# A change to a kernel

A Trainium2 kernel in Tile for eight cores. Each change is traced through the code before it is run; then its result is given, and at the end why.

## The inputs

From the reference program:

~~~python
D_MODEL = 1024
BATCH = 1
SEQ = 1024
DEPTH = 2
N_MIXERS = 2
EXPAND = 2
E = EXPAND * D_MODEL
A_HEADS = 4
A_DH = E // A_HEADS
A_CONV = 4
QKV_BLOCK = 4
CHUNK = 64
B_CONV = 3
PLE_DIM = 256
N_A = (DEPTH + 1) // 2
N_B = DEPTH // 2
ALPHA = (2.0 * DEPTH) ** 0.25
BETA = (8.0 * DEPTH) ** -0.25
LN_EPS = 1e-5
GN_EPS = 1e-6
kernel_name = "hybrid_mlstm_shortconv_deepnorm"
_drawn_inputs = setup_float32
def setup_float32(seed: int = 0) -> dict:
    key = jax.random.key(0)
    ks = jax.random.split(key, 24)
    nrm = jax.random.normal
    f32 = jnp.float32
    return {
        "x": nrm(ks[0], (BATCH, SEQ, D_MODEL), f32),
        "p": nrm(ks[1], (DEPTH, BATCH, SEQ, PLE_DIM), f32),
        "a_w_in": nrm(ks[2], (N_A, D_MODEL, 3 * E + 2 * A_HEADS), f32) * D_MODEL ** -0.5,
        "a_conv_w": nrm(ks[3], (N_A, A_CONV, E), f32) * A_CONV ** -0.5,
        "a_conv_b": 0.01 * nrm(ks[4], (N_A, E), f32),
        "a_w_q": nrm(ks[5], (N_A, E // QKV_BLOCK, QKV_BLOCK, QKV_BLOCK), f32) * QKV_BLOCK ** -0.5,
        "a_w_k": nrm(ks[6], (N_A, E // QKV_BLOCK, QKV_BLOCK, QKV_BLOCK), f32) * QKV_BLOCK ** -0.5,
        "a_w_v": nrm(ks[7], (N_A, E // QKV_BLOCK, QKV_BLOCK, QKV_BLOCK), f32) * QKV_BLOCK ** -0.5,
        "a_b_i": 0.1 * nrm(ks[8], (N_A, A_HEADS), f32),
        "a_b_f": jnp.linspace(3.0, 6.0, A_HEADS, dtype=f32)[None, :] + 0.1 * nrm(ks[9], (N_A, A_HEADS), f32),
        "a_gn_w": 1.0 + 0.02 * nrm(ks[10], (N_A, E), f32),
        "a_skip": 1.0 + 0.02 * nrm(ks[11], (N_A, E), f32),
        "a_w_out": nrm(ks[12], (N_A, E, D_MODEL), f32) * (E ** -0.5) * BETA,
        "b_w_in": nrm(ks[13], (N_B, D_MODEL, 4 * E), f32) * D_MODEL ** -0.5,
        "b_conv_w": nrm(ks[14], (N_B, B_CONV, E), f32) * B_CONV ** -0.5,
        "b_w_out": nrm(ks[15], (N_B, E, D_MODEL), f32) * (E ** -0.5) * BETA,
        "ln_g": 1.0 + 0.02 * nrm(ks[16], (DEPTH, D_MODEL), f32),
        "ln_b": 0.02 * nrm(ks[17], (DEPTH, D_MODEL), f32),
        "ple_w": nrm(ks[18], (DEPTH, PLE_DIM, D_MODEL), f32) * PLE_DIM ** -0.5,
        "ple_gate_w": nrm(ks[19], (DEPTH, D_MODEL, D_MODEL), f32) * D_MODEL ** -0.5,
    }
def setup_float32(seed=0):
    import zlib
    import numpy as np
    out = dict(_drawn_inputs(seed))
    spreads = {}
    factors = {'a_conv_b': 8.0, 'a_b_i': 64.0, 'a_gn_w': 47.093, 'a_skip': 43.168}
    for name, (base, spread) in spreads.items():
        noise = np.random.default_rng([zlib.crc32(name.encode()), seed]).standard_normal(out[name].shape)
        drawn = base * np.exp(spread * noise) if base else spread * noise
        out[name] = __import__('jax').numpy.asarray(drawn.astype(out[name].dtype))
    for name, factor in factors.items():
        out[name] = (out[name] * factor).astype(out[name].dtype)
    return out
def setup_inputs():
    return {k: jnp.asarray(v).astype(jnp.bfloat16) for k, v in setup_float32(0).items()}
~~~

## The kernel

This version passes the check below. Parts that the changes do not touch are left out, as marked.

~~~python
import contextlib
from concourse import bass, mybir
from concourse.kernels.custom_comms.operand import DstId, remote_transfer
from concourse.libnrt import (
    PhysicalAddress,
    get_dma_mask_from_physical,
    logical_to_physical_core_id,
)
from concourse.masks import make_identity
BF = mybir.dt.bfloat16
F32 = mybir.dt.float32
ALU = mybir.AluOpType
ACT = mybir.ActivationFunctionType
ALPHA = 4.0 ** 0.25
LN_EPS = 1e-5
GN_EPS = 1e-6
PAD = 4
def input_shard_spec():
    return {}
def kernel(tc, ins, outs):
    nc = tc.nc
    SP = nc.sync
    P = 128
# ... lines 24 to 28 left out
    vpid = nc.vector.partition_id()
    vpar = vpid % 2
    with contextlib.ExitStack() as st:
        W = st.enter_context(tc.tile_pool(name="W", bufs=1, side="left"))
        PS = st.enter_context(tc.tile_pool(name="PS", bufs=8, space=bass.MemoryType.PSUM))
        def bank(name):
            return PS.tile([P, 512], F32, name=name, tag="bank")
        def bank16(name):
            return PS.tile([P, 1024], BF, name=name, tag="bank")
        st.enter_context(tc.manual_schedule())
        vpid2 = (vpid // 2) * 2 + 1 - vpid % 2
        V_, S_, G_ = nc.vector, nc.scalar, nc.gpsimd
        mm = nc.tensor.matmul
        yall = W.tile([P, 8, 4, 64], BF, name="yall")
        halo = W.tile([P, 9, 32], BF, name="halo")
        rx = W.tile([P, 8192], BF, name="rx")
        xm_o = rx[:, 0 : 2 * (PAD + 1024)].rearrange("p (c t) -> p c t", c=2)
        xc_o = rx[:, 4096 : 4096 + 2048].rearrange("p (c t) -> p c t", c=2)
        ident = W.tile([P, P], BF, name="ident")
        identf = W.tile([P, P], F32, name="identf")
        rows = W.tile([P, P], BF, name="rows")
        rows2 = W.tile([P, P], BF, name="rows2")
        pen2 = W.tile([P, 2, 64], F32, name="pen2")
        vec2 = W.tile([P, P], F32, name="vec2")
        vall = W.tile([P, 7, 16], F32, name="vall")
        wsel = W.tile([P, 3, 4, 4], BF, name="wsel")
# ... lines 55 to 60 stand in the diff
        o1024 = W.tile([P, P], BF, name="o1024")
        tri = W.tile([P, P], F32, name="tri")
        bdm = W.tile([P, 32, 4], BF, name="bdm")
        vecs = W.tile([P, 7, 4], F32, name="vecs")
        gnh = W.tile([P, 4], F32, name="gnh")
        lng2 = W.tile([P, 2, 8, 64], BF, name="lng2")
        lnb2 = W.tile([P, 2, 8, 64], BF, name="lnb2")
        xoT = W.tile([P, 8, P], BF, name="xoT")
        pTt = W.tile([P, 2, 2, P], BF, name="pTt")
        pleA = W.tile([P, 8, P], BF, name="pleA")
        pleB = W.tile([P, 8, P], BF, name="pleB")
        w_pl = W.tile([P, 2, 2, 1024], BF, name="w_pl")
        w_outA = W.tile([P, 16, 1024], BF, name="w_outA", tag="wo", bufs=1)
        w_gA = W.tile([P, 8, 1024], BF, name="w_gA", tag="wg", bufs=1)
        stX = contextlib.ExitStack()
        stL = contextlib.ExitStack()
        stE = contextlib.ExitStack()
        E = stE.enter_context(tc.tile_pool(name="E", bufs=1, side="right"))
        xT = E.tile([P, 8, 1024], BF, name="xT")
        xTo = E.tile([P, 8, 8, 64], BF, name="xTo")
        w_xm = E.tile([P, 8, 256], BF, name="w_xm")
# ... lines 82 to 88 stand in the diff
        xr = x_in.rearrange("(b p) d -> p b d", p=P)
        for b0, b1 in ((0, 1), (1, 2), (2, 4)):
            SP.dma_start(out=xn[:, b0:b1, :], in_=xr[:, b0:b1, :])
        SP.dma_start(out=w_xm[:], in_=a_w[:, :, bass.ds(spid * 256, 256)])
        for b0, b1 in ((4, 6), (6, 8)):
            SP.dma_start(out=xn[:, b0:b1, :], in_=xr[:, b0:b1, :])
        SP.dma_start(out=w_g[:, :, 0:1], in_=a_w[:, :, bass.ds(sh + 6144, 1)])
        SP.dma_start(out=w_g[:, :, 1:2], in_=a_w[:, :, bass.ds(sh + 6148, 1)])
        for w_t, base in ((w_z, 4096), (w_o, 2048)):
            SP.dma_start(out=w_t[:, :, 0:256], in_=a_w[:, :, bass.ds(spid * 256 + base, 256)])
# ... lines 99 to 105 stand in the diff
        AQ.dma_start(out=rows[64:80, :], in_=flatv("a_conv_b"))
        AQ.dma_start(out=rows[80:96, :], in_=flatv("a_gn_w"))
        AQ.dma_start(out=rows[96:112, :], in_=flatv("a_skip"))
        for j, nm in ((0, "a_w_q"), (1, "a_w_k"), (2, "a_w_v")):
# ... lines 110 to 117 stand in the diff
        V_.memset(rows2[:], 0.0)
        V_.memset(pen2[:], 0.0)
        G_.affine_select(out=tri[:], in_=onesf[:], pattern=[[1, P]], compare_op=ALU.is_ge,
                         fill=0.0, base=0, channel_multiplier=-1)
        make_identity(nc, identf[:])
        G_.affine_select(out=bdm[:], in_=bdm[:], pattern=[[-4, 32], [0, 4]], compare_op=ALU.is_ge,
                         fill=0.0, base=0, channel_multiplier=1)
        G_.affine_select(out=bdm[:], in_=bdm[:], pattern=[[4, 32], [0, 4]], compare_op=ALU.is_ge,
                         fill=0.0, base=3, channel_multiplier=-1)
        G_.affine_select(out=pen2[:], in_=pen2[:], pattern=[[64, 2], [1, 64]], compare_op=ALU.is_ge,
                         fill=1e30, base=0, channel_multiplier=-1)
        AQ.dma_start(out=gb[:, 0:1], in_=ins["a_b_i"][0, bass.ds(gpid // 2, 1)].partition_broadcast(P))
        AQ.dma_start(out=gb[:, 1:2], in_=ins["a_b_f"][0, bass.ds(gpid // 2, 1)].partition_broadcast(P))
        AQ.dma_start(out=pn[:], in_=p_in[:, 0, bass.ds(gpid * 128, 128), :].rearrange("l t d -> t l d"))
# ... lines 132 to 144 stand in the diff
        def transposes(b):
            pt = bank16("pt")
            for k in range(8):
                nc.tensor.transpose(pt[:, k * P : (k + 1) * P], xn[:, b, k * P : (k + 1) * P], ident[:])
            dst = xT[:, :, b * P : (b + 1) * P]
            src = pt[:].rearrange("p (k t) -> p k t", k=8)
            if b % 2:
# ... lines 152 to 180 stand in the diff
        V_.tensor_copy(vecs[:, :, 0:2], vall[:, :, bass.ds(vpid * 2, 2)])
        V_.tensor_copy(vecs[:, :, 2:4], vall[:, :, bass.ds(vpid2 * 2, 2)])
        cw = lambda c, t: vecs[:, t, c : c + 1]
# ... lines 184 to 205 stand in the diff
        ig = L.tile([P, 8], F32, name="ig")
        fg = L.tile([P, 8], F32, name="fg")
        V_.tensor_scalar_add(ig[:], pgv[:, 0, :], gbf[:, 0:1])
        V_.tensor_scalar_add(fg[:], pgv[:, 1, :], gbf[:, 1:2])
        na = L.tile([P, 8], F32, name="na")
        V_.scalar_tensor_tensor(out=na[:], in0=fg[:], scalar=-1.0, in1=fg[:], op0=ALU.mult, op1=ALU.min)
        ex = L.tile([P, 8], F32, name="ex")
        S_.activation(ex[:], na[:], ACT.Exp)
# ... lines 214 to 243 stand in the diff
        def proj_own(w_t, c):
            pp = bank("poz")
            for k in range(8):
                mm(pp[:], lhsT=w_t[:, k, c * P : (c + 1) * P],
                   rhs=xTo[:, k, :, :].rearrange("p m r -> p (m r)"), start=k == 0, stop=k == 7)
            return pp
        def proj_z(c):
            S_.activation(zs[:, c, :], proj_own(w_z, c)[:], ACT.Silu)
        def proj_o(c):
            to = L.tile([P, 512], BF, name="to", bufs=2)
            S_.activation(to[:], proj_own(w_o, c)[:], ACT.Tanh, scale=0.5)
# ... lines 255 to 260 stand in the diff
        mm(pA[:, 0:8], lhsT=onesf[:], rhs=lfp[:], start=False, stop=True)
        Ac = L.tile([P, 8], F32, name="Ac")
        V_.tensor_copy(Ac[:], pA[:, 0:8])
# ... lines 264 to 286 stand in the diff
        nc.tensor.transpose(pT[0:8, P : 2 * P], Ac[:], identf[:])
        bT = L.tile([8, 2, P], F32, name="bT")
        V_.tensor_copy(bT[:], pT[0:8, 0 : 2 * P].rearrange("p (q t) -> p q t", q=2))
# ... lines 290 to 301 stand in the diff
        V_.tensor_copy(bm[:], pq[0:1, 0:8])
        pmx = L.tile([1, 8], F32, name="pmx")
        V_.memset(pmx[:], 0.0)
        V_.tensor_tensor_scan(out=pmx[:, 1:8], data0=bm[:, 0:7], data1=bm[:, 0:7], initial=0.0,
                              op0=ALU.max, op1=ALU.max)
        pm = bank("pm")
        for c in range(4):
# ... lines 309 to 314 stand in the diff
        V_.tensor_copy(pmT[:], pq2[0:8, 0:1])
        Mr = L.tile([8, 3, P], BF, name="Mr")
        mf = L.tile([8, P], F32, name="mf")
        V_.tensor_scalar_max(Mr[:, 0, :], cm[:], pmT[:])
# ... lines 319 to 322 left out
        V_.tensor_copy(MMo[:], Mr[:].rearrange("p q (u r) -> p q u r", u=2)[:, :, bass.ds(vpar, 1), :])
        proj_o(0)
        Mb = L.tile([P, 8, 64], F32, name="Mb")
        Mbm = L.tile([P, 8, 64], F32, name="Mbm", tag="f32b", bufs=1)
        encm = L.tile([P, 8, 64], F32, name="encm")
        for hb in range(2):
            pb = bank("pb")
            for m in range(4):
                sl_ = ident[0:8, 4 * hb + m : 4 * hb + m + 1].to_broadcast([8, P])
                mm(pb[:, m * P : (m + 1) * P], lhsT=sl_, rhs=MMo[:, 0:2, :].rearrange("p q r -> p (q r)"),
                   start=True, stop=False, skip_group_check=True)
                mm(pb[:, m * P + 64 : (m + 1) * P], lhsT=sl_, rhs=MMo[:, 2, :], start=False, stop=True,
                   skip_group_check=True)
            pbv = pb[:].rearrange("p (m q r) -> p m q r", m=4, q=2)
            sl = slice(4 * hb, 4 * hb + 4)
            V_.tensor_copy(Mb[:, sl, :], pbv[:, :, 0, :])
            S_.activation(encm[:, sl, :], pbv[:, :, 1, :], ACT.Exp, scale=-1.0)
        V_.tensor_tensor(out=Mbm[:], in0=Mb[:], in1=pen2[:, bass.ds(vpar, 1), :].to_broadcast([P, 8, 64]), op=ALU.add)
        spans = [[], []]
        tot = [0, 0]
        for hf in range(2):
            for i in range(4 * hf + 4):
                n = (4 * hf + 4 - max(i, 4 * hf)) * 64
                spans[hf].append((tot[hf], n))
                tot[hf] += n
        Dh = [L.tile([P, tot[hf]], BF, name=f"D{hf}") for hf in range(2)]
        for hf in range(2):
            for i, (o, n) in enumerate(spans[hf]):
                m0 = max(i, 4 * hf)
                bia = bg_[:, i : i + 1]
                if i >= 4 * hf:
                    S_.activation(Dh[hf][:, o : o + 64], Mbm[:, i, :], ACT.Exp, bias=bia, scale=-1.0)
                    o, n, m0 = o + 64, n - 64, m0 + 1
# ... lines 356 to 387 stand in the diff
        xcf = xco[:].rearrange("p c m r -> p c (m r)")
        proj_o(3)
        V_.tensor_copy(xoT[:], xT[:, :, bass.ds(vpid * 128, 128)])
        stE.close()
        C = st.enter_context(tc.tile_pool(name="C", bufs=1, side="right", reuse_waits="tile"))
        order = []
        for gi in range(4):
            order += [("cg", gi), ("hx", gi)]
        for gi in range(4):
            order += [("z", gi), ("bg", gi)]
# ... lines 398 to 400 left out
        def load_chunk(i, pool, tag, bufs, gate=None):
            key = order[i]
            t = pool.tile([P, 8, 512], BF, name="ch", tag=tag, bufs=bufs)
            if gate is not None:
                V_.tensor_copy(t[0:1, 0, 0:1], gate)
            c0 = col0[key[0]] + key[1] * 512
            SP.dma_start(out=t[:], in_=b_w[:, :, c0 : c0 + 512])
# ... lines 408 to 411 left out
        for c in range(4):
            pp = bank("pqp")
            mm(pp[:], lhsT=Mq[:, c, :], rhs=xcf[:, c, :], start=True, stop=True)
            if c % 2:
                V_.tensor_copy(qp[:, c, :], pp[:])
            else:
                S_.copy(qp[:, c, :], pp[:])
        y = L.tile([P, 8, 4, 64], BF, name="y", tag="bfb", bufs=1)
        ev = encm[:].rearrange("p m r -> p (m r)")
        def scores(hf):
            for i, (o, n) in enumerate(spans[hf]):
                pp = bank("psc")
                t0 = max(i, 4 * hf) * 64
                for c in range(4):
                    mm(pp[:, 0:n], lhsT=xcs(c)[:, i * P : (i + 1) * P], rhs=qp[:, c, t0 : t0 + n],
                       start=c == 0, stop=c == 3)
                V_.tensor_mul(Dh[hf][:, o : o + n], pp[:, 0:n], Dh[hf][:, o : o + n])
# ... lines 429 to 442 left out
        def numerator(hf):
# ... lines 444 to 446 left out
            for c2 in range(2):
                pp = bank("pnum")
                for c in range(2):
                    av(hf, pp, 256 * c, lambda i: V[:, i, (2 * c2 + c) * P : (2 * c2 + c + 1) * P], c == 0)
                pv = pp[:].rearrange("p (c t) -> p c t", c=2)
                S_.activation(sq[:, 2 * c2 : 2 * c2 + 2, :], pv, ACT.Square)
                V_.tensor_mul(t2[:, 2 * c2 : 2 * c2 + 2, :], pv, G[:, 2 * c2 : 2 * c2 + 2, hs])
            return sq, t2
        def variance(hf, sq, dde):
            pvar = bank("pvar")
            for c in range(4):
                mm(pvar[:, 0:256], lhsT=o512[:], rhs=sq[:, c, :], start=c == 0, stop=c == 3)
            rs = L.tile([P, 256], F32, name="rs", bufs=1)
            V_.tensor_add(rs[:], pvar[:, 0:256], dde[:])
            rsb = L.tile([P, 256], BF, name="rsb", bufs=2)
            S_.activation(rsb[:], rs[:], ACT.Abs_reciprocal_sqrt)
            return rsb
        def finish_y(hf, t2, rsb):
            V_.tensor_mul(t2[:], t2[:], rsb[:].unsqueeze(1).to_broadcast([P, 4, 256]))
# ... lines 466 to 470 left out
        for c in range(4):
            V_.scalar_tensor_tensor(out=X[:, c, :], in0=xcf[:, c, :], scalar=skp(c), in1=zs[:, c, :],
                                    op0=ALU.mult, op1=ALU.mult)
# ... lines 474 to 479 left out
        pt = bank16("ptp")
        nc.tensor.transpose(pt[:, 512 : 512 + P], rows2[:], ident[:])
        for l in range(2):
            for k in range(2):
                nc.tensor.transpose(pt[:, (2 * l + k) * P : (2 * l + k + 1) * P], pn[:, l, k * P : (k + 1) * P], ident[:])
        S_.copy(pTt[:], pt[:, 0:512].rearrange("p (l k t) -> p l k t", l=2, k=2))
        V_.tensor_copy(vec2[:], pt[:, 512 : 512 + P])
        rsb1 = variance(1, sq1, dde1)
        finish_y(1, t21, rsb1)
        inc = cc.remote_dma_broadcast_einops(
# ... lines 490 to 496 stand in the diff
                    for k in range(2):
# ... lines 498 to 503 stand in the diff
        T = st.enter_context(tc.tile_pool(name="T", bufs=1, side="left", reuse_waits="tile"))
        load_chunk(4, C, "ch", NC1, gate=yall[0:1, 0, 0, 0:1])
        NC2 = 4
        for i in range(5, 5 + NC2):
            load_chunk(i, T, "ch2", NC2)
        def late_chunks(i0, i1):
            for i in range(i0, i1):
                load_chunk(i, *((C, "ch", NC1) if i < 14 else (T, "ch2", NC2)))
        def flat(t):
            return t.rearrange("p d t -> p (d t)")
        hv = lambda t, u: t[:, :, 64 * u : 64 * u + 64]
        def out_a(u, pacc, kts):
            for kt in kts:
                h, half, c2 = kt // 4, (kt // 2) % 2, kt % 2
                q = (half if u == 0 else 1 - half) * 2 + c2
                for d in range(8):
                    mm(pacc[:, d * 64 : d * 64 + 64], lhsT=w_outA[:, kt, d * P : (d + 1) * P],
                       rhs=yall[:, 2 * h + u, q, :], start=kt == 0 and d == 0, stop=kt == 15, skip_group_check=True)
        class Norm:
            def __init__(self, l, u, pacc, xres, dst):
                self.l, self.u, self.dst = l, u, dst
                self.r = T.tile([P, 8, 64], BF, name="ln_r", bufs=2)
                self.s2 = T.tile([P, 8, 64], BF, name="ln_s", bufs=2)
                V_.scalar_tensor_tensor(out=self.r[:], in0=hv(xres, u), scalar=ALPHA,
                                        in1=pacc[:].rearrange("p (d t) -> p d t", d=8), op0=ALU.mult, op1=ALU.add)
                S_.activation(self.s2[:], self.r[:], ACT.Square)
            def stats(self):
                self.pst = bank("pst")
                for j, src in ((0, self.r), (1, self.s2)):
                    for d in range(8):
                        mm(self.pst[:, 64 * j : 64 * j + 64], lhsT=o1024[:], rhs=src[:, d, :], start=d == 0, stop=d == 7)
            def apply(self):
# ... lines 536 to 551 stand in the diff
            for d in range(8):
                for k in range(8):
# ... lines 554 to 564 stand in the diff
        out_a(0, pac0, range(16))
        n0 = Norm(0, 0, pac0, xoT, x1)
        out_a(1, pac1, range(8))
        n0.stats()
        n0.apply()
        out_a(1, pac1, range(8, 16))
        w_outB = W.tile([P, 16, 1024], BF, name="w_outB", tag="wo", bufs=1)
        def load_out_b(q):
            SP.dma_start(out=w_outB[:, 4 * q : 4 * q + 4, :], in_=wob[:, 4 * q : 4 * q + 4, :])
# ... lines 574 to 583 stand in the diff
                for k in range(8):
                    mm(pp[:, d * P + t0 : d * P + t1], lhsT=ch[:, k, d * P : (d + 1) * P],
                       rhs=x2[:, k, t0:t1], start=k == 0, stop=k == 7)
        g = T.tile([P, 16, 2 + P], BF, name="g")
        u_ = T.tile([P, 16, P], BF, name="u_")
# ... lines 589 to 595 stand in the diff
                    chunk_mm(("cg", 0), pc, t0, t0 + 64)
                    chunk_mm(("hx", 0), ph, t0, t0 + 64)
            else:
                pc, ph = bank("pb_c"), bank("pb_h")
                chunk_mm(("cg", gi), pc, 0, P)
# ... lines 601 to 651 stand in the diff
                    mm(pacc[:, d * 64 : d * 64 + 64], lhsT=w_outB[:, kt, d * P : (d + 1) * P],
                       rhs=bz[:, kt, 64 * u : 64 * u + 64], start=kt == 0 and d == 0, stop=kt == 15,
                       skip_group_check=True)
        x3 = T.tile([P, 8, P], BF, name="x3")
# ... lines 656 to 670 stand in the diff
                base = arm.logical - lg
                phys = lambda r: logical_to_physical_core_id(base + r, arm.node_id_4, trn_type="TRN2")
                root = phys(0)
                pa = PhysicalAddress.from_phys(root)
                cc.remote_dma_fused([remote_transfer(
                    dst_ids=[DstId(rid=pa.rid, pnc=pa.pnc)],
                    dma_engine_mask=get_dma_mask_from_physical(arm.pa.phys, root), remote_sem=sem.sem,
                    src=ob[us, :], dst=fin[us, lg, :])])
                if lg == 0:
                    n = sum(bin(get_dma_mask_from_physical(phys(r), root)).count("1") for r in range(8))
# ... lines 681 to 696 stand in the diff
~~~

## The check

Each version is built for the chip and then run in the instruction-level simulator with its race detector on. The run must end, and the outputs must be finite and agree with the reference within bounds. A version can fail by a data race, a semaphore race, a deadlock, NaN or inf, wrong values, a read of memory that it has not written, or a refusal by the build. The simulator fills memory that was never written with NaN and refuses most reads of bytes that still belong to an earlier tile. Tile gives a tile its slot at its first write; tiles of one tag take their slots in the order in which the code first writes them, while other ready work may be reordered; a deadlock over slots is found when the kernel is built. The race detector takes semaphore waits and drains, with what follows from them, as order. Queue order serves between TensorE's matmuls and transposes, except in the row-tile case below; on another engine it does not order a compute instruction's write after an earlier compute instruction's read, whatever the distance. It also counts as data races, when nothing orders them, two engines on one PSUM bank and 32-partition quadrant, reads included; two matmuls from different row tiles of one tiling mode into one bank and quadrant; and two Pool instructions in which different Q7 cores both read or both write the same 16 partitions, the cores being counted from each operand's start partition. A wait on an engine's compute instruction covers its earlier compute instructions. Most reads of SBUF or PSUM bytes last written under another tensor's name are refused, padding included.

## Change 1, to the kernel above

~~~diff
--- before.py
+++ after.py
@@ -55,6 +55,7 @@
         wraw = W.tile([P, 3, 4, 4], BF, name="wraw")
         gb = W.tile([P, 2], BF, name="gb")
         pn = W.tile([P, 2, 256], BF, name="pn")
+        epst = W.tile([P, 1], F32, name="epst")
         onesf = W.tile([P, P], F32, name="onesf")
         ones = W.tile([P, P], BF, name="ones")
         o512 = W.tile([P, P], BF, name="o512")
@@ -82,7 +83,7 @@
         w_g = E.tile([P, 8, 2], BF, name="w_g")
         w_o = E.tile([P, 8, 512], BF, name="w_o")
         w_z = E.tile([P, 8, 512], BF, name="w_z")
-        Xp = stX.enter_context(tc.tile_pool(name="Xp", bufs=1, side="left"))
+        Xp = stX.enter_context(tc.tile_pool(name="Xp", bufs=1, side="right"))
         xn = Xp.tile([P, 8, 1024], BF, name="xn")
         spid2 = (spid // 2) * 2 + 1 - spid % 2
         sh = spid // 2
@@ -99,7 +100,12 @@
             SP.dma_start(out=w_t[:, :, 256:512], in_=a_w[:, :, bass.ds(spid2 * 256 + base, 256)])
         AQ = nc.gpsimd
         gpid = nc.gpsimd.partition_id()
+        gpar = gpid % 2
+        V_.memset(ones[:], 1.0)
         V_.memset(rows[:], 0.0)
+        pw = bank("warm")
+        for i in range(20):
+            mm(pw[:, 0:P], lhsT=ones[:], rhs=ones[:], start=True, stop=True)
         make_identity(nc, ident[:])
         flatv = lambda nm: ins[nm].rearrange("u (c p) -> (u c) p", p=P)
         AQ.dma_start(out=rows[0:64, :], in_=ins["a_conv_w"][0].rearrange("t (c p) -> (t c) p", p=P))
@@ -110,8 +116,10 @@
             src = ins[nm][0].rearrange("(c g) i o -> (g i) c o", g=32)
             AQ.dma_start(out=wraw[:, j], in_=src[:, bass.ds((gpid // 2) * 4, 4), :])
         V_.memset(bdm[:], 1.0)
+        V_.memset(epst[:], LN_EPS)
+        V_.memset(rx[:, 2 * (PAD + 1024) : 4096], 0.0)
+        V_.memset(rx[:, 6144:8192], 0.0)
         V_.memset(onesf[:], 1.0)
-        V_.memset(ones[:], 1.0)
         V_.memset(o512[:], 1.0 / 512)
         V_.memset(o1024[:], 1.0 / 1024)
         V_.memset(halo[:, 0:1, :], 0.0)
@@ -132,13 +140,10 @@
         AQ.dma_start(out=rows2[0:16, :], in_=flatv("ln_g"))
         AQ.dma_start(out=rows2[16:32, :], in_=flatv("ln_b"))
         AQ.dma_start(out=rows2[32:80, :], in_=ins["b_conv_w"][0].rearrange("t (c p) -> (t c) p", p=P))
-        G_.memset(rx[:, 2 * (PAD + 1024) : 4096], 0.0)
-        G_.memset(rx[:, 6144:8192], 0.0)
         gwa = ins["ple_gate_w"].rearrange("l (k p) n -> l p k n", p=P)
         woa = ins["a_w_out"][0].rearrange("(k p) n -> p k n", p=P)
         wob = ins["b_w_out"][0].rearrange("(k p) n -> p k n", p=P)
         SP.dma_start(out=w_pl[:], in_=ins["ple_w"].rearrange("l (k p) n -> p l k n", p=P))
-        SP.dma_start(out=w_gA[:, 0:4, :], in_=gwa[0][:, 0:4, :])
         cc = st.enter_context(tc.collective(
             replica_groups=[list(range(8))], shared_outs=[rx[:], yall[:], halo[:]], sems=6))
         s_xm, s_xc, s_y, s_h, s_f0, s_f1 = cc.sems
@@ -152,29 +157,25 @@
                 S_.copy(dst, src)
             else:
                 V_.tensor_copy(dst, src)
-        for b in range(4):
-            transposes(b)
-        stL_tiles = {}
-        pm_xm = {}
+        L = stL.enter_context(tc.tile_pool(name="L1", bufs=1, side="left"))
+        xm = L.tile([P, 2, PAD + 1024], BF, name="xm")
+        xc = L.tile([P, 2, 1024], BF, name="xc")
+        V_.memset(xm[:, :, 0:PAD], 0.0)
         def proj_xm(th):
             for c in range(2):
                 pp = bank("pxm")
                 for k in range(8):
                     mm(pp[:], lhsT=w_xm[:, k, c * P : (c + 1) * P], rhs=xT[:, k, th * 512 : (th + 1) * 512],
                        start=k == 0, stop=k == 7)
-                pm_xm[th, c] = pp
+                S_.copy(xm[:, c, PAD + th * 512 : PAD + (th + 1) * 512], pp[:])
+        par_view = lambda t: t.rearrange("p k (m u r) -> p k m u r", u=2, r=64)
+        def own_x(th):
+            G_.tensor_copy(xTo[:, :, 4 * th : 4 * th + 4, :],
+                           par_view(xT[:])[:, :, 4 * th : 4 * th + 4, bass.ds(gpar, 1), :])
+        for b in range(4):
+            transposes(b)
         proj_xm(0)
-        for b in range(4, 8):
-            transposes(b)
-        stX.close()
-        L = stL.enter_context(tc.tile_pool(name="L", bufs=1, side="left", reuse_waits="tile"))
-        xm = L.tile([P, 2, PAD + 1024], BF, name="xm")
-        xc = L.tile([P, 2, 1024], BF, name="xc")
-        V_.memset(xm[:, :, 0:PAD], 0.0)
-        def evac_xm(th):
-            for c in range(2):
-                S_.copy(xm[:, c, PAD + th * 512 : PAD + (th + 1) * 512], pm_xm[th, c][:])
-        evac_xm(0)
+        own_x(0)
         pt = bank16("ptv")
         nc.tensor.transpose(pt[:, 0:P], rows[:], ident[:])
         V_.tensor_copy(vall[:].rearrange("p a c -> p (a c)"), pt[:, 0:112])
@@ -184,22 +185,40 @@
         cb = lambda c: vecs[:, 4, c : c + 1]
         skp = lambda c: vecs[:, 6, c : c + 1]
         bcw = lambda t, c: vec2[:, 32 + 16 * t + c : 33 + 16 * t + c]
+        def conv(th, c):
+            acc = L.tile([P, 512], F32, name="acc", tag="f32a", bufs=2)
+            for t in (3, 2, 1, 0):
+                o = PAD - 3 + t + th * 512
+                if t == 3:
+                    V_.tensor_scalar_mul(acc[:], xm[:, c, o : o + 512], cw(c, t))
+                else:
+                    V_.scalar_tensor_tensor(out=acc[:], in0=xm[:, c, o : o + 512], scalar=cw(c, t),
+                                            in1=acc[:], op0=ALU.mult, op1=ALU.add)
+            return acc
+        def silu_xc(th, c, acc):
+            S_.activation(xc[:, c, th * 512 : (th + 1) * 512], acc[:], ACT.Silu, bias=cb(c))
+        for b in range(4, 8):
+            transposes(b)
+        stX.close()
+        L = stL.enter_context(tc.tile_pool(name="L", bufs=1, side="left", reuse_waits="tile"))
+        own_x(1)
+        wqT = L.tile([P, 4, P], BF, name="wqT")
+        wkT = L.tile([P, 4, P], BF, name="wkT")
+        wvB = L.tile([P, 4, P], BF, name="wvB")
+        Mq = L.tile([P, 4, P], BF, name="Mq")
+        G_.tensor_copy(wsel[:, :, 0:2, :], wraw[:, :, bass.ds(gpar * 2, 2), :])
+        G_.tensor_copy(wsel[:, :, 2:4, :], wraw[:, :, bass.ds(2 - gpar * 2, 2), :])
+        bds = [wvB] + [L.tile([P, 4, P], BF, name="bd", bufs=2) for _ in range(2)]
+        for j, bd in ((2, wvB), (0, bds[1]), (1, bds[2])):
+            for c in range(4):
+                G_.tensor_tensor(out=bd[:, c, :].rearrange("p (g o) -> p g o", o=4), in0=bdm[:],
+                                 in1=wsel[:, j, c : c + 1, :].to_broadcast([P, 32, 4]), op=ALU.mult)
+        a00 = conv(0, 0)
         pg = bank("pg")
         for b in range(8):
             for k in range(8):
                 mm(pg[:, 2 * b : 2 * b + 2], lhsT=xT[:, k, b * P : (b + 1) * P], rhs=w_g[:, k, :],
                    start=k == 0, stop=k == 7)
-        def conv(th):
-            for c in range(2):
-                acc = L.tile([P, 512], F32, name="acc", tag="f32a", bufs=2)
-                for t in (3, 2, 1, 0):
-                    o = PAD - 3 + t + th * 512
-                    if t == 3:
-                        V_.tensor_scalar_mul(acc[:], xm[:, c, o : o + 512], cw(c, t))
-                    else:
-                        V_.scalar_tensor_tensor(out=acc[:], in0=xm[:, c, o : o + 512], scalar=cw(c, t),
-                                                in1=acc[:], op0=ALU.mult, op1=ALU.add)
-                S_.activation(xc[:, c, th * 512 : (th + 1) * 512], acc[:], ACT.Silu, bias=cb(c))
         gbf = L.tile([P, 2], F32, name="gbf")
         V_.tensor_copy(gbf[:], gb[:])
         pgv = pg[:, 0:16].rearrange("p (b q) -> p q b", q=2)
@@ -214,30 +233,36 @@
         ln = L.tile([P, 8], F32, name="ln")
         S_.activation(ln[:], ex[:], ACT.Ln, bias=1.0)
         proj_xm(1)
-        evac_xm(1)
-        conv(0)
-        par_view = lambda t: t.rearrange("p k (m u r) -> p k m u r", u=2, r=64)
-        V_.tensor_copy(xTo[:], par_view(xT[:])[:, :, :, bass.ds(vpar, 1), :])
+        silu_xc(0, 0, a00)
+        silu_xc(0, 1, conv(0, 1))
         lf = L.tile([P, 8], F32, name="lf")
         V_.scalar_tensor_tensor(out=lf[:], in0=fg[:], scalar=0.0, in1=ln[:], op0=ALU.min, op1=ALU.subtract)
         lfp = L.tile([P, 8], F32, name="lfp")
         V_.memset(lfp[:], 0.0)
         V_.tensor_tensor_scan(out=lfp[:, 1:8], data0=onesf[:, 0:7], data1=lf[:, 0:7], initial=0.0,
                               op0=ALU.mult, op1=ALU.add)
-        conv(1)
-        for arm in tc.SwitchCoreId([mybir.EngineType.Pool], n=256):
-            lg = arm.logical % 8
-            base = arm.logical - lg
-            peer = logical_to_physical_core_id(base + (lg ^ 1), arm.node_id_4, trn_type="TRN2")
-            pa = PhysicalAddress.from_phys(peer)
-            mask = get_dma_mask_from_physical(arm.pa.phys, peer)
-            for src, dst, sem in ((xm, xm_o, s_xm), (xc, xc_o, s_xc)):
+        silu_xc(1, 0, conv(1, 0))
+        silu_xc(1, 1, conv(1, 1))
+        def swap(src, dst, sem):
+            for arm in tc.SwitchCoreId([mybir.EngineType.Pool], n=256):
+                lg = arm.logical % 8
+                base = arm.logical - lg
+                peer = logical_to_physical_core_id(base + (lg ^ 1), arm.node_id_4, trn_type="TRN2")
+                pa = PhysicalAddress.from_phys(peer)
+                mask = get_dma_mask_from_physical(arm.pa.phys, peer)
                 cc.remote_dma_fused([remote_transfer(
                     dst_ids=[DstId(rid=pa.rid, pnc=pa.pnc)], dma_engine_mask=mask, remote_sem=sem.sem,
                     src=src[:], dst=dst[:])])
-            n = bin(mask).count("1")
-            cc.wait_inc(s_xm, n, acquire=[xm_o[:]])
-            cc.wait_inc(s_xc, n, acquire=[xc_o[:]])
+                cc.wait_inc(sem, bin(mask).count("1"), acquire=[dst[:]])
+        swap(xm, xm_o, s_xm)
+        G_.memset(w_gA[0:1, 0, 0:1], 0.0)
+        SP.dma_start(out=w_gA[:, 0:4, :], in_=gwa[0][:, 0:4, :])
+        swap(xc, xc_o, s_xc)
+        G_.memset(w_gA[0:1, 4, 0:1], 0.0)
+        SP.dma_start(out=w_gA[:, 4:8, :], in_=gwa[0][:, 4:8, :])
+        for q in range(4):
+            G_.memset(w_outA[0:1, 4 * q, 0:1], 0.0)
+            SP.dma_start(out=w_outA[:, 4 * q : 4 * q + 4, :], in_=woa[:, 4 * q : 4 * q + 4, :])
         G = L.tile([P, 4, 512], BF, name="G")
         X = L.tile([P, 4, 512], BF, name="X")
         zs = L.tile([P, 4, 512], BF, name="zs", tag="bfa", bufs=1)
@@ -255,6 +280,20 @@
             V_.scalar_tensor_tensor(out=G[:, c, :], in0=to[:], scalar=1.0, in1=zs[:, c, :],
                                     op0=ALU.add, op1=ALU.mult)
             V_.tensor_scalar_mul(G[:, c, :], G[:, c, :], gnh[:, c : c + 1])
+        xms = lambda c: (xm[:] if c < 2 else xm_o)[:, c % 2, :]
+        xcs = lambda c: (xc[:] if c < 2 else xc_o)[:, c % 2, :]
+        V = L.tile([P, 8, 512], BF, name="V")
+        vsum = L.tile([P, 8], F32, name="vsum")
+        vmean = L.tile([P, 8], F32, name="vmean")
+        def make_v(s):
+            pp = bank("pv")
+            for c in range(4):
+                mm(pp[:, c * P : (c + 1) * P], lhsT=xms(c)[:, PAD + s * P : PAD + (s + 1) * P],
+                   rhs=wvB[:, c, :], start=True, stop=True)
+            S_.activation(V[:, s, :], pp[:], ACT.Copy, accum_out=vsum[:, s : s + 1])
+            V_.tensor_scalar_mul(vmean[:, s : s + 1], vsum[:, s : s + 1], 1.0 / 512)
+            V_.tensor_scalar(out=V[:, s, :], in0=V[:, s, :], scalar1=vmean[:, s : s + 1], scalar2=None,
+                             op0=ALU.subtract)
         proj_z(0)
         pA = bank("pA")
         mm(pA[:, 0:8], lhsT=tri[:], rhs=lf[:], start=True, stop=False)
@@ -264,23 +303,6 @@
         bg_ = L.tile([P, 8], F32, name="bgate")
         V_.tensor_sub(bg_[:], ig[:], Ac[:])
         V_.tensor_scalar_mul(gnh[:], vecs[:, 5, :], 0.5)
-        wqT = L.tile([P, 4, P], BF, name="wqT")
-        wkT = L.tile([P, 4, P], BF, name="wkT")
-        wvB = L.tile([P, 4, P], BF, name="wvB")
-        Mq = L.tile([P, 4, P], BF, name="Mq")
-        V_.tensor_copy(wsel[:, :, 0:2, :], wraw[:, :, bass.ds(vpar * 2, 2), :])
-        V_.tensor_copy(wsel[:, :, 2:4, :], wraw[:, :, bass.ds(2 - vpar * 2, 2), :])
-        wqr, wkr, wvr = wsel[:, 0], wsel[:, 1], wsel[:, 2]
-        bds = []
-        for raw in (wqr, wkr):
-            bd = L.tile([P, 4, P], BF, name="bd", bufs=2)
-            for c in range(4):
-                V_.tensor_tensor(out=bd[:, c, :].rearrange("p (g o) -> p g o", o=4), in0=bdm[:],
-                                 in1=raw[:, c : c + 1, :].to_broadcast([P, 32, 4]), op=ALU.mult)
-            bds.append(bd)
-        for c in range(4):
-            V_.tensor_tensor(out=wvB[:, c, :].rearrange("p (g o) -> p g o", o=4), in0=bdm[:],
-                             in1=wvr[:, c : c + 1, :].to_broadcast([P, 32, 4]), op=ALU.mult)
         proj_z(1)
         pT = bank("pTg")
         nc.tensor.transpose(pT[0:8, 0:P], bg_[:], identf[:])
@@ -290,12 +312,14 @@
         cm = L.tile([8, P], F32, name="cm")
         V_.tensor_tensor_scan(out=cm[:], data0=bT[:, 0, :], data1=bT[:, 0, :], initial=0.0,
                               op0=ALU.max, op1=ALU.max)
-        for bd, dstT in zip(bds, (wqT, wkT)):
+        for bd, dstT in zip(bds[1:], (wqT, wkT)):
             pt = bank16("ptw")
             for c in range(4):
                 nc.tensor.transpose(pt[:, c * P : (c + 1) * P], bd[:, c, :], ident[:])
             S_.copy(dstT[:], pt[:, 0:512].rearrange("p (c t) -> p c t", c=4))
         proj_z(2)
+        for s in range(4):
+            make_v(s)
         pq = bank("pq")
         nc.tensor.transpose(pq[0:1, 0:8], cm[:, P - 1 : P], identf[0:8, 0:8])
         bm = L.tile([1, 8], F32, name="bm")
@@ -309,6 +333,8 @@
             mm(pm[:, c * P : (c + 1) * P], lhsT=wqT[:, c, :], rhs=wkT[:, c, :], start=True, stop=True)
         V_.tensor_scalar_mul(Mq[:].rearrange("p c t -> p (c t)"), pm[:], 512.0 ** -0.5)
         proj_z(3)
+        for s in range(4, 8):
+            make_v(s)
         pq2 = bank("pq2")
         nc.tensor.transpose(pq2[0:8, 0:1], pmx[:], identf[0:1, 0:1])
         pmT = L.tile([8, 1], F32, name="pmT")
@@ -356,32 +382,8 @@
                 if n:
                     S_.activation(Dh[hf][:, o : o + n], Mb[:, m0 : m0 + n // 64, :].rearrange("p m r -> p (m r)"),
                                   ACT.Exp, bias=bia, scale=-1.0)
-        xms = lambda c: (xm[:] if c < 2 else xm_o)[:, c % 2, :]
-        xcs = lambda c: (xc[:] if c < 2 else xc_o)[:, c % 2, :]
-        V = L.tile([P, 8, 512], BF, name="V")
-        vsum = L.tile([P, 8], F32, name="vsum")
-        vmean = L.tile([P, 8], F32, name="vmean")
-        def make_v(s):
-            pp = bank("pv")
-            for c in range(4):
-                mm(pp[:, c * P : (c + 1) * P], lhsT=xms(c)[:, PAD + s * P : PAD + (s + 1) * P],
-                   rhs=wvB[:, c, :], start=True, stop=True)
-            S_.activation(V[:, s, :], pp[:], ACT.Copy, accum_out=vsum[:, s : s + 1])
-            V_.tensor_scalar_mul(vmean[:, s : s + 1], vsum[:, s : s + 1], 1.0 / 512)
-            V_.tensor_scalar(out=V[:, s, :], in0=V[:, s, :], scalar1=vmean[:, s : s + 1], scalar2=None,
-                             op0=ALU.subtract)
         proj_o(1)
-        for s in range(4):
-            make_v(s)
         proj_o(2)
-        for s in range(4, 8):
-            make_v(s)
-        V_.tensor_copy(w_gA[0:1, 4, 0:1], rx[0:1, 4096:4097])
-        for q in range(4):
-            V_.tensor_copy(w_outA[0:1, 4 * q, 0:1], rx[0:1, 4096:4097])
-        SP.dma_start(out=w_gA[:, 4:8, :], in_=gwa[0][:, 4:8, :])
-        for q in range(4):
-            SP.dma_start(out=w_outA[:, 4 * q : 4 * q + 4, :], in_=woa[:, 4 * q : 4 * q + 4, :])
         xco = L.tile([P, 4, 8, 64], BF, name="xco", tag="bfb", bufs=1)
         V_.tensor_copy(xco[:, 0:2], par_view(xc[:])[:, :, :, bass.ds(vpar, 1), :])
         V_.tensor_copy(xco[:, 2:4], par_view(xc_o)[:, :, :, bass.ds(vpar, 1), :])
@@ -490,7 +492,7 @@
             yall[:].rearrange("p s c r -> p s (c r)"), y[:].rearrange("p s c r -> p s (c r)"),
             remote_sem=s_y, rearrange="R p S f -> S p R f")
         cc.wait_inc(s_y, inc, acquire=[yall[:]])
-        for l, dst in ((0, pleA), (1, pleB)):
+        def embed(l, dst):
             for hb in range(2):
                 pp = bank("pple")
                 for d in range(4):
@@ -498,6 +500,7 @@
                         mm(pp[:, d * P : (d + 1) * P], lhsT=w_pl[:, l, k, (4 * hb + d) * P : (4 * hb + d + 1) * P],
                            rhs=pTt[:, l, k, :], start=k == 0, stop=k == 1)
                 S_.mul(dst[:, 4 * hb : 4 * hb + 4, :].rearrange("p d t -> p (d t)"), pp[:], 0.5)
+        embed(0, pleA)
         V_.tensor_copy(lng2[:].rearrange("p l d t -> p (l d) t"), vec2[:, 0:16].unsqueeze(2).to_broadcast([P, 16, 64]))
         V_.tensor_copy(lnb2[:].rearrange("p l d t -> p (l d) t"), vec2[:, 16:32].unsqueeze(2).to_broadcast([P, 16, 64]))
         stL.close()
@@ -536,16 +539,15 @@
                 nm = T.tile([P, 64], BF, name="ln_m", bufs=2)
                 mq = T.tile([P, 64], F32, name="ln_q", bufs=2)
                 rr = T.tile([P, 64], BF, name="ln_rr", bufs=2)
+                t = T.tile([P, 8, 64], BF, name="ln_t", bufs=2)
+                S_.activation(mq[:], self.pst[:, 0:64], ACT.Square)
                 V_.tensor_copy(nm[:], self.pst[:, 0:64])
-                S_.activation(mq[:], self.pst[:, 0:64], ACT.Square)
                 V_.scalar_tensor_tensor(out=mq[:], in0=mq[:], scalar=-1.0, in1=self.pst[:, 64:128],
                                         op0=ALU.mult, op1=ALU.add)
-                V_.tensor_scalar(out=mq[:], in0=mq[:], scalar1=0.0, scalar2=LN_EPS, op0=ALU.max, op1=ALU.add)
-                S_.activation(rr[:], mq[:], ACT.Abs_reciprocal_sqrt)
-                t = T.tile([P, 8, 64], BF, name="ln_t", bufs=2)
+                S_.activation(rr[:], mq[:], ACT.Abs_reciprocal_sqrt, bias=epst[:])
                 V_.tensor_sub(t[:], self.r[:], nm[:].unsqueeze(1).to_broadcast([P, 8, 64]))
+                V_.tensor_mul(t[:], t[:], lng2[:, self.l])
                 V_.tensor_mul(t[:], t[:], rr[:].unsqueeze(1).to_broadcast([P, 8, 64]))
-                V_.tensor_mul(t[:], t[:], lng2[:, self.l])
                 V_.tensor_add(hv(self.dst, self.u), t[:], lnb2[:, self.l])
         def gate(u, w_t, x1):
             pp = bank("pgt")
@@ -554,11 +556,15 @@
                     mm(pp[:, d * 64 : d * 64 + 64], lhsT=w_t[:, k, d * P : (d + 1) * P], rhs=hv(x1, u)[:, k, :],
                        start=k == 0, stop=k == 7)
             return pp
-        def gated(u, pp, x1, ple, dst):
+        def with_ple(u, x1, ple):
+            xp = T.tile([P, 8, 64], BF, name="xp", bufs=2)
+            V_.tensor_add(xp[:], hv(ple, u), hv(x1, u))
+            return xp
+        def gated(u, pp, xp, ple, dst):
             th_ = T.tile([P, 8, 64], BF, name="th", bufs=2)
             S_.activation(flat(th_[:]), pp[:], ACT.Tanh, scale=0.5)
-            V_.scalar_tensor_tensor(out=th_[:], in0=th_[:], scalar=1.0, in1=hv(ple, u), op0=ALU.add, op1=ALU.mult)
-            V_.tensor_add(dst, th_[:], hv(x1, u))
+            V_.tensor_mul(th_[:], th_[:], hv(ple, u))
+            V_.tensor_add(dst, th_[:], xp[:])
         x1 = T.tile([P, 8, P], BF, name="x1")
         x2 = T.tile([P, 8, P], BF, name="x2")
         pac0, pac1 = bank("pac0"), bank("pac1")
@@ -574,10 +580,13 @@
         load_out_b(0)
         load_out_b(1)
         n1 = Norm(0, 1, pac1, xoT, x1)
+        xp0 = with_ple(0, x1, pleA)
         pg0 = gate(0, w_gA, x1)
         n1.stats()
         n1.apply()
-        gated(0, pg0, x1, pleA, hv(x2, 0))
+        xp1 = with_ple(1, x1, pleA)
+        gated(0, pg0, xp0, pleA, hv(x2, 0))
+        embed(1, pleB)
         def chunk_mm(key, pp, t0, t1):
             ch = chunks[key]
             for d in range(4):
@@ -589,7 +598,16 @@
         pc, ph = bank("pb_c"), bank("pb_h")
         pg1 = gate(1, w_gA, x1)
         w_gB = W.tile([P, 8, 1024], BF, name="w_gB", tag="wg", bufs=1)
-        gated(1, pg1, x1, pleA, hv(x2, 1))
+        gated(1, pg1, xp1, pleA, hv(x2, 1))
+        def conv_b(gi):
+            uf = T.tile([P, 4, 126], F32, name="uf", bufs=2)
+            for d in range(4):
+                c = 4 * gi + d
+                V_.tensor_scalar_mul(uf[:, d, :], g[:, c, 4 : 2 + P], bcw(2, c))
+                V_.scalar_tensor_tensor(out=uf[:, d, :], in0=g[:, c, 3 : 1 + P], scalar=bcw(1, c),
+                                        in1=uf[:, d, :], op0=ALU.mult, op1=ALU.add)
+                V_.scalar_tensor_tensor(out=u_[:, c, 2:], in0=g[:, c, 2:P], scalar=bcw(0, c),
+                                        in1=uf[:, d, :], op0=ALU.mult, op1=ALU.add)
         for gi in range(4):
             if gi == 0:
                 for t0 in (0, 64):
@@ -601,51 +619,45 @@
                 chunk_mm(("hx", gi), ph, 0, P)
             cgs = T.tile([P, 4, P], BF, name="cgs", bufs=2)
             S_.copy(flat(cgs[:]), pc[:])
+            V_.tensor_mul(g[:, 4 * gi : 4 * gi + 4, 2:], ph[:].rearrange("p (d t) -> p d t", d=4), cgs[:])
             if gi == 1:
                 late_chunks(9, 11)
             if gi == 2:
                 late_chunks(11, 13)
+            if gi == 3:
+                gl = T.tile([P, 16, 2], BF, name="gl")
+                V_.tensor_copy(gl[:], g[:, :, P : P + 2])
+                inc = cc.remote_dma_broadcast_einops(halo[:, 1:9, :], gl[:].rearrange("p c t -> p (c t)"),
+                                                     remote_sem=s_h, repeat="R p f -> S p R f")
+                cc.wait_inc(s_h, inc, acquire=[halo[:]])
                 load_out_b(2)
-            if gi == 3:
                 late_chunks(13, 16)
                 load_out_b(3)
                 for q in range(2):
                     SP.dma_start(out=w_gB[:, 4 * q : 4 * q + 4, :], in_=gwa[1][:, 4 * q : 4 * q + 4, :])
-            V_.tensor_mul(g[:, 4 * gi : 4 * gi + 4, 2:], ph[:].rearrange("p (d t) -> p d t", d=4), cgs[:])
-        gl = T.tile([P, 16, 2], BF, name="gl")
-        V_.tensor_copy(gl[:], g[:, :, P : P + 2])
-        inc = cc.remote_dma_broadcast_einops(halo[:, 1:9, :], gl[:].rearrange("p c t -> p (c t)"), remote_sem=s_h,
-                                             repeat="R p f -> S p R f")
-        cc.wait_inc(s_h, inc, acquire=[halo[:]])
+            if gi:
+                conv_b(gi - 1)
+        bz = T.tile([P, 16, P], BF, name="bz")
         for gi in range(4):
-            uf = T.tile([P, 4, 126], F32, name="uf", bufs=2)
-            for d in range(4):
-                c = 4 * gi + d
-                V_.tensor_scalar_mul(uf[:, d, :], g[:, c, 4 : 2 + P], bcw(2, c))
-                V_.scalar_tensor_tensor(out=uf[:, d, :], in0=g[:, c, 3 : 1 + P], scalar=bcw(1, c),
-                                        in1=uf[:, d, :], op0=ALU.mult, op1=ALU.add)
-                V_.scalar_tensor_tensor(out=u_[:, c, 2:], in0=g[:, c, 2:P], scalar=bcw(0, c),
-                                        in1=uf[:, d, :], op0=ALU.mult, op1=ALU.add)
-            if gi == 0:
-                bz = T.tile([P, 16, P], BF, name="bz")
             pz, pbg = bank("pb_z"), bank("pb_b")
             chunk_mm(("z", gi), pz, 0, P)
             zsb = T.tile([P, 4, P], BF, name="zsb", bufs=2)
             S_.activation(flat(zsb[:]), pz[:], ACT.Silu)
             chunk_mm(("bg", gi), pbg, 0, P)
-            V_.tensor_mul(bz[:, 4 * gi : 4 * gi + 4, :], pbg[:].rearrange("p (d t) -> p d t", d=4), zsb[:])
-            if gi == 2:
-                V_.tensor_copy(g[:, :, 0:2], halo[:, bass.ds(vpid, 1), :].rearrange("p u (c t) -> p (u c) t", t=2))
-                ue = T.tile([P, 16, 2], F32, name="ue")
-                ut = T.tile([P, 16, 2], F32, name="ut")
-                for t in range(3):
-                    wv_ = vec2[:, 32 + 16 * t : 48 + 16 * t].unsqueeze(2).to_broadcast([P, 16, 2])
-                    V_.tensor_mul((ue if t == 0 else ut)[:], g[:, :, t : t + 2], wv_)
-                    if t:
-                        V_.tensor_add(ue[:] if t == 1 else u_[:, :, 0:2], ue[:], ut[:])
-                V_.tensor_mul(bz[:, 0:8, :], bz[:, 0:8, :], u_[:, 0:8, :])
-            if gi >= 2:
-                V_.tensor_mul(bz[:, 4 * gi : 4 * gi + 4, :], bz[:, 4 * gi : 4 * gi + 4, :], u_[:, 4 * gi : 4 * gi + 4, :])
+            sl = slice(4 * gi, 4 * gi + 4)
+            V_.tensor_mul(bz[:, sl, :], pbg[:].rearrange("p (d t) -> p d t", d=4), zsb[:])
+            if gi == 0:
+                conv_b(3)
+            V_.tensor_mul(bz[:, sl, 2:], bz[:, sl, 2:], u_[:, sl, 2:])
+        V_.tensor_copy(g[:, :, 0:2], halo[:, bass.ds(vpid, 1), :].rearrange("p u (c t) -> p (u c) t", t=2))
+        ue = T.tile([P, 16, 2], F32, name="ue")
+        ut = T.tile([P, 16, 2], F32, name="ut")
+        for t in range(3):
+            wv_ = vec2[:, 32 + 16 * t : 48 + 16 * t].unsqueeze(2).to_broadcast([P, 16, 2])
+            V_.tensor_mul((ue if t == 0 else ut)[:], g[:, :, t : t + 2], wv_)
+            if t:
+                V_.tensor_add(ue[:], ue[:], ut[:])
+        V_.tensor_mul(bz[:, :, 0:2], bz[:, :, 0:2], ue[:])
         def out_b(u, pacc, kts):
             for kt in kts:
                 for d in range(8):
@@ -656,15 +668,15 @@
         ob = T.tile([P, 1024], BF, name="ob")
         fin = rx[:].rearrange("p (s d) -> p s d", s=8)
         ov = out.rearrange("u (s v p) d -> v p (u s) d", v=2, p=64)
-        def emit_out(u, pp):
+        def emit_out(u, pp, xp):
             oT = T.tile([P, 8, 64], BF, name="oT", bufs=2)
-            gated(u, pp, x3, pleB, oT[:])
-            px = bank16("px")
-            for d in range(8):
-                nc.tensor.transpose(px[0:64, d * P : (d + 1) * P], oT[:, d, :], ident[:])
+            gated(u, pp, xp, pleB, oT[:])
             us = slice(64 * u, 64 * u + 64)
-            V_.tensor_copy(ob[us, 0:512], px[0:64, 0:512])
-            S_.copy(ob[us, 512:1024], px[0:64, 512:1024])
+            for hb in range(2):
+                px = bank16("px")
+                for d in range(4):
+                    nc.tensor.transpose(px[0:64, d * P : (d + 1) * P], oT[:, 4 * hb + d, :], ident[:])
+                (V_.tensor_copy if hb else S_.copy)(ob[us, 512 * hb : 512 * hb + 512], px[0:64, 0:512])
             sem = (s_f0, s_f1)[u]
             for arm in tc.SwitchCoreId([mybir.EngineType.Pool], n=256):
                 lg = arm.logical % 8
@@ -681,16 +693,18 @@
                     cc.wait_inc(sem, n, acquire=[fin[us]])
             SP.dma_start(out=ov[u], in_=fin[us])
         pac0, pac1 = bank("pbc0"), bank("pbc1")
-        out_b(0, pac0, range(16))
+        out_b(1, pac1, range(16))
+        n1 = Norm(1, 1, pac1, x2, x3)
+        out_b(0, pac0, range(8))
+        n1.stats()
+        n1.apply()
+        out_b(0, pac0, range(8, 16))
         n0 = Norm(1, 0, pac0, x2, x3)
-        out_b(1, pac1, range(8))
+        xp1 = with_ple(1, x3, pleB)
+        pg1 = gate(1, w_gB, x3)
         n0.stats()
         n0.apply()
-        out_b(1, pac1, range(8, 16))
-        n1 = Norm(1, 1, pac1, x2, x3)
+        xp0 = with_ple(0, x3, pleB)
         pg0 = gate(0, w_gB, x3)
-        n1.stats()
-        n1.apply()
-        emit_out(0, pg0)
-        pg1 = gate(1, w_gB, x3)
-        emit_out(1, pg1)
+        emit_out(1, pg1, xp1)
+        emit_out(0, pg0, xp0)
~~~

### Trace

1. Hunks in order.
 - `epst` [P,1] F32 is added to W.
 - `Xp` moves to the right side.
 - `gpar` is new, `memset(ones)` moves earlier, and 20 matmuls go into bank `warm`.
 - The `rx` filler memsets move from Pool to Vector; `epst` is filled.
 - The early `w_gA` load is removed.
 - Pool `L1` holds `xm` and `xc`; `proj_xm` evacuates at once; `own_x` builds `xTo` on Pool.
 - `conv` is split, and `wsel`/`bd`/`wvB` are built on Pool.
 - The swap becomes two calls, with `w_gA`/`w_outA` loads paced by Pool memsets.
 - `make_v` moves earlier.
 - `embed(1)` moves after `stL.close()`.
 - Norm uses `bias=epst`, and `gated` takes `xp`.
 - `conv_b` and the halo exchange move into the first chunk loop; `ue` replaces `u_[:, :, 0:2]`.
 - The tail runs u=1 first, and `px` is split into two banks.

2. Pools. On the right the order is E, then Xp, and `stX.close()` pops Xp while E stays. On the left it is W, L1, L; `stL.close()` pops L, then L1. L opens with `reuse_waits="tile"`, so any former `xn` bytes it takes wait for transposes 4 to 7. L1 takes fresh bytes. T also has `reuse_waits`, which covers the outgoing sends' reads of `xm` and `xc`. The nesting holds.

3. Space for W+T+C, since T gains `xp` (2 × 1024 bytes).
 - W: 4096+576+16384 for `yall`, `halo`, `rx` = 21056. The small tiles through `gnh` bring 27208. `lng2`, `lnb2`, `xoT`, `pTt`, `pleA`, `pleB` add 11264: 38472. `w_pl` 8192, `w_outA` 32768, `w_gA` 16384: 95816.
 - T: chunks 32768; `ln_r`, `ln_s`, `ln_t` 6144; `ln_m`, `ln_q`, `ln_rr` 1024; `x1`, `x2`, `x3` 6144; `th` 2048; `xp` 2048; `g` 4160; `u_` 4096; `uf` 4032; `cgs`, `zsb` 4096; `gl`, `ue`, `ut` 320; `bz` 4096; `ob` 2048; `oT` 2048: 75072.
 - C: NC1 is on an unprinted line. Chunks 0 to 4 and 9 to 13 suggest five slots, 40960.
 
 The sum is 211848, with under 100 bytes more if the 4-byte tiles round to 32. The Trainium skill's SBUF page gives about 208 KiB usable, 212992. About 1 KiB remains; it fits if NC1 is five.

4. Does the warm-up read unwritten bytes? `V_.memset(ones[:], 1.0)` now precedes `mm(pw[:, 0:P], lhsT=ones[:], rhs=ones[:]...)`. Each matmul starts afresh, all are TensorE writes in queue order, and no reader exists. The bank is free again after the twentieth.

5. First half of x. Transposes 0 to 3 write `xT` columns 0..511. `proj_xm(0)` reads exactly these and `own_x(0)` takes m=0..3, the same columns. `own_x(1)` comes after transposes 4 to 7. Shapes are out [P,8,4,64], in [P,8,4,1,64]. Both operands are SBUF, legal for GpSimd, and `gpar` comes from Pool's own `partition_id`.

6. `conv(0,0)` reads from PAD-3 to PAD+511. The pad columns come from `V_.memset(xm[:, :, 0:PAD], 0.0)`, the rest from `S_.copy` in `proj_xm(0)`. At call time L is the second pool. `acc` slots: a00 in 0, conv(0,1) in 1; conv(1,0) needs slot 0, released by `silu_xc(0, 0, a00)`, which is issued earlier. Scalar reaches that after Exp, Ln and the copies of `proj_xm(1)`, none of which waits for conv(1,0). No cycle arises.

7. Pool work on weights. `wsel` is written whole (0:2 and 2:4) from `wraw`, then read. `bds = [wvB, bd, bd]` maps j=2,0,1, that is v,q,k, and `zip(bds[1:], (wqT, wkT))` matches. Every operand starts at partition 0, so core k keeps the same 16 partitions. Pool's RAW dependencies are between named tiles that Tile tracks. The one-element memsets also start at partition 0.

8. Split swap. Can Pool block forever? Pool sends `xm`, waits on s_xm for popcount(mask), then sends `xc` and waits on s_xc. The peer's `xm` send depends on its own `proj_xm(1)`, ahead of any PE instruction needing `xm_o`. PE first stalls at `make_v(0)`, after `proj_z(2)`, and `wvB` was built by Pool before the swap. Neither send depends on the later stall. Each semaphore has one sender and one wait, and `acquire=[dst[:]]` orders the readers. SP waits for the memsets, whose Pool work depends on nothing later on SP.

9. `rx` fillers on Vector: final remote writes on root cover 2056..4095 and 6144..8191. Are they ordered after root's memsets? The memsets precede Vector's even-b `xT` copies, which feed `xm`, `xc` and later `y`; every core waits for `y` from root before any final send. Root's PE reads of `xm_o` and `xc_o` likewise precede its `y`. That closes it.

10. `make_v` early: `V`, `vsum`, `vmean` carry their own tags. At s=0 bank `pv` is filled and read by one activation; s=7 is the same. The long-lived tiles nearby are few, well short of eight banks. `embed(1, pleB)` reads `w_pl` and `pTt`, both in W, so closing L does not hurt it.

11. Norm. `Abs_reciprocal_sqrt` of var+1e-5 with an fp32 [P,1] bias is a legal pointer operand. The dropped max with 0 matters only if E[r²]−mean² falls below −1e-5; r spans 1024 features with spread of order one or more. Scalar and Vector both read `pst`; Tile serializes engines on a bank. Multiplying by `lng2` before `rr` only alters rounding. (t+1)·ple+x1 equals t·ple+(ple+x1). `xp` slots: xp0, xp1, then the tail's xp1, xp0, after both first readers are issued.

12. Conv b. g is multiplied before `conv_b(gi-1)`: trip 1 does groups c 0..3, trip 3 does 8..11, and `conv_b(3)` runs in the z loop's trip 0. All read `g[:, c, 2:130]`, written already. `gl` in trip 3 follows the last g write. `bz[:, sl, 2:]` uses `u_` 2..127. For the edge, `ue` = g[0:2]w0 + g[1:3]w1 + g[2:4]w2, with g[0:2] from `halo`; `bz[:, :, 0:2]` has not yet been multiplied by u. Columns 0..1 of `u_` are no longer read.

13. Slots: `w_gB` is first written in trip 3, after pg1's reads of `w_gA`. Chunks 14 and 15 take the slots of 5 and 6 (hx2, cg3), whose reads are issued before. Tail: `pac1` is filled first with start at kt=0, d=0; `n1` owns half 1. `px` per hb receives columns 0..511, read by one engine. Pool on root waits for s_f1 before its u=0 send; others do not depend on that wait.

14. Weighing: no fault was found. The riskiest access is the early `make_v` read of `xm_o`, closed by `cc.wait_inc(sem, bin(mask).count("1"), acquire=[dst[:]])`. The narrow SBUF margin, with NC1 unprinted, is the residual doubt. The version is expected to pass.

Verdict before the run: it passes the check (chance of passing: 82 in 100).

### Result

The version passed the check.

## Why change 1 passed

A near version failed with a data race:

~~~text
concourse.bass_interp.WorkerRaceCondition: Worker process crashed during simulation: 1 (exit code 1)
Worker 1 raised bass_rust.RaceCondition: Multi-core race on rx_108: prior op issued by core 0, current op issued by core 7 (detected on core 0)
WRITE(rx_108) without proper synchronization with prior op WRITE(rx_108) which is core 0 Pool instruction #50, but this WRITE is only synchronized with core 0 Pool instructions through #48.
Prior Instruction I-1529 :  PL Memset out=[dt.bfloat16@rx_108_set+6144:[[8192, 128], [1, 2048]]] mode=Const constant=0  update:S[Pool_88]+=2 layer=timed_kernel
[cut]
~~~

From that version to this one:

~~~diff
--- before.py
+++ after.py
@@ -118,4 +118,6 @@
         V_.memset(bdm[:], 1.0)
         V_.memset(epst[:], LN_EPS)
+        V_.memset(rx[:, 2 * (PAD + 1024) : 4096], 0.0)
+        V_.memset(rx[:, 6144:8192], 0.0)
         V_.memset(onesf[:], 1.0)
         V_.memset(o512[:], 1.0 / 512)
@@ -262,6 +264,4 @@
             G_.memset(w_outA[0:1, 4 * q, 0:1], 0.0)
             SP.dma_start(out=w_outA[:, 4 * q : 4 * q + 4, :], in_=woa[:, 4 * q : 4 * q + 4, :])
-        G_.memset(rx[:, 2 * (PAD + 1024) : 4096], 0.0)
-        G_.memset(rx[:, 6144:8192], 0.0)
         G = L.tile([P, 4, 512], BF, name="G")
         X = L.tile([P, 4, 512], BF, name="X")
~~~

The riskiest spot is `rx` on core 0. Its padding is zeroed locally, then overwritten by the peers' final sends into `fin`, a view of the same 8192 columns. Core 7's slot is columns 7168 to 8191, inside `rx[:, 6144:8192]`.

The message names the near version's pair: core 0's Pool memset at 6144, Pool instruction #50, against core 7's write, which is synchronized only through #48. Those `G_.memset` lines stood after the `w_outA` memsets. #48 is likely the last of those, whose completion the SP load waits for. Nothing on the path to core 7 waited for #50. Later Pool sends are no proof: issue order is not completion order.

Here both memsets are on Vector, before `V_.tensor_copy(dst, src)` for even `b`. That copy feeds `xT`, `xm`, `xc` and core 0's `y`. Core 7 reads `yall` only after `cc.wait_inc(s_y, inc, acquire=[yall[:]])`, and its `ob` descends from that read. A wait on a Vector instruction covers earlier ones, a rule stated with the check, so the memset is ordered. The memsets also precede `tc.collective(... shared_outs=[rx[:], ...])`; whether that place alone suffices is not run. The starting kernel's Pool memsets stood before that call too, which likely protected them.

On a chip. No chip run of this version is shown, and a pass in the simulator leaves that open.

The trace in hindsight. The forecast was right. Step 9 decided it: it asked whether the final writes follow the `rx` memsets and closed it through Vector, `y` and `yall`, the chain the near version lacked.

These three statements are false. Step 8: Pool "waits on s_xm for popcount(mask), then sends `xc`"; `cc.wait_inc` by default executes nothing and holds later accesses of `acquire=` buffers, so Pool issues the `xc` swap without that wait. Step 13: "Pool on root waits for s_f1 before its u=0 send"; it does not, for the same reason. Step 11 says that the dropped max with 0 matters only below minus 1e-5; max(v, 0) + 1e-5 and v + 1e-5 differ for every negative v. None of the three changes the outcome.

Step 3's sum, 211848, recounts exactly. It rested on a guess of five slots for the unprinted NC1; the pass shows that the space fits, not the value of NC1.

To carry over. When a local fill of a buffer that peers later write is moved, follow a completion wait from that fill to each sender; a later send on the same Pool queue does not supply it, whereas for a fill that is itself on Vector, waited-for later Vector work does.
